# A change to a kernel

A Trainium2 kernel in raw Bass. Each change is traced through the code before it is run; then its result is given, and at the end why.

## The inputs

From the reference program:

~~~python
D_MODEL = 1024
BATCH = 1
SEQ = 512
DEPTH = 2
GRID_W = 64
CTX_LEN = 256
EPS = 1e-6
NEG_INF = -1e30
MIX_WIDTH = D_MODEL
A_GROUPS = 4
A_CHUNK = 128
A_WIDTH = MIX_WIDTH // 2
A_GDIM = A_WIDTH // A_GROUPS
B_HEADS = 8
B_WIDTH = MIX_WIDTH - A_WIDTH
B_HDIM = B_WIDTH // B_HEADS
NA_ROWS = 8
NA_COLS = 16
NA_QCB = NA_COLS
NA_KCB = 2 * NA_COLS
C_HEADS = 16
C_KV_HEADS = 4
C_HDIM = D_MODEL // C_HEADS
C_QBLOCK = 128
ROPE_THETA = 10000.0
D_FF = 2816
CONV_W = 3
N_EVEN = (DEPTH + 1) // 2
N_ODD = DEPTH // 2
IN_AB = 2 * A_WIDTH + 3 * B_WIDTH
IN_C = (C_HEADS + 2 * C_KV_HEADS) * C_HDIM
HEAD_DIM = 64
MLA_HEADS = 6
MLA_NOPE = 64
MLA_ROPE = 32
MLA_V = 64
MLA_QK = MLA_NOPE + MLA_ROPE
Q_LORA = 256
KV_LORA = 128
SWA_HEADS = 6
SWA_KV_HEADS = 2
SWA_GROUP = SWA_HEADS // SWA_KV_HEADS
WINDOW = 128
SB_HEADS = 4
BLOCK = 128
NUM_BUCKETS = 32
MAX_DISTANCE = 128
MLA_WIDTH = MLA_HEADS * MLA_V
SWA_WIDTH = SWA_HEADS * HEAD_DIM
SB_WIDTH = SB_HEADS * HEAD_DIM
def setup_inputs(seed=0):
    out = dict(first_inputs(seed))
    for name, value in second_inputs(seed + 1).items():
        if name != "x":
            out[name + "_2"] = value
    return out
def setup_inputs(seed=0):
    import zlib
    import numpy as np
    out = dict(_drawn_inputs(seed))
    spreads = {}
    factors = {'a_b_s': 2.946,
     'a_v_g': 5.291,
     'b_rpb': 5.953,
     'c_q_g': 8.0,
     'c_k_g': 8.0,
     'conv_b': 5.393,
     'q_a_norm_2': 8.0,
     'mla_q_norm_2': 8.0,
     'mla_k_norm_2': 8.0,
     'swa_q_norm_2': 7.894,
     'swa_k_norm_2': 8.0,
     'sinks_2': 200.0,
     'rel_bias_2': 2.862}
    for name, (base, spread) in spreads.items():
        noise = np.random.default_rng([zlib.crc32(name.encode()), seed]).standard_normal(out[name].shape)
        drawn = base * np.exp(spread * noise) if base else spread * noise
        out[name] = __import__('jax').numpy.asarray(drawn.astype(out[name].dtype))
    for name, factor in factors.items():
        out[name] = (out[name] * factor).astype(out[name].dtype)
    return out
~~~

## The kernel

This version passes the check below. Parts that the changes do not touch are left out, as marked.

~~~python
from contextlib import ExitStack
import numpy as np
import concourse.bass as bass
from concourse import mybir
F32 = mybir.dt.float32
F32R = mybir.dt.float32r
I32 = mybir.dt.int32
ALU = mybir.AluOpType
ACT = mybir.ActivationFunctionType
AX_X = mybir.AxisListType.X
P = 128
D = 1024
KT = D // P
TX = 512
TC = 256
T0 = TX + TC
# ... lines 17 to 34 left out
               ("kv_a", 2), ("out_norm", 16), ("conv", 2 * 44 * 4), ("freq", 1), ("half", 1)):
    COLS[_n] = NCOL
    NCOL += _k
def parts(T):
# ... lines 39 to 45 stand in the diff
        self.K, self.sem = K, K.sem
        self.base, self.c_next = dict(K.total), len(K.chunks)
        for name, n in self.counts().items():
            K.total[name] = K.total.get(name, 0) + n
        K.phases.append(self)
    def counts(self):
        return {}
    def at(self, name, n=0):
        return self.base.get(name, 0) + n
# ... lines 55 to 65 left out
    def drained(self, eng):
        for s in range(6):
            eng.wait_ge(self.sem[f"out_free{s}"], self.at(f"out_free{s}"))
        for s in ("qn_ready", "o_done", "st_done"):
            eng.wait_ge(self.sem[s], self.at(s))
    def take(self, pe, T, i):
        R = self.ring(T)
        if i == 0:
            self.drained(pe)
# ... lines 75 to 86 left out
    def dve(self, e): pass
    def pool(self, e): pass
def add_chunk(K, src, a, b, used):
    K.chunks.append((src, a, b, used))
def up_chunk(K, w, col, used, n=P):
# ... lines 92 to 94 left out
def load_chunk(K, sp, c, n=0, src=None):
    if c < K.loaded or c >= len(K.chunks):
        return
    K.loaded = c + 1
    own, a, b, _ = K.chunks[c]
    src = own if src is None else src
    if c >= RAW:
        sp.wait_ge(K.sem["w_lo"], c - RAW + 1 + n * LC)
    dst = K.raw[:, c % RAW, 0:a * b].rearrange("p (a b) -> p a b", a=a)
    sp.dma_start(dst, src).then_inc(K.sem[f"raw_in{c % RAW}"], 16)
def split_hi(K, act, c, n=0):
    if c >= len(K.chunks):
        return
    _, a, b, _ = K.chunks[c]
# ... lines 109 to 112 left out
def split_lo(K, pool, c, n=0):
    if c >= len(K.chunks):
        return
    _, a, b, _ = K.chunks[c]
    pool.wait_ge(K.sem["w_hi"], c + 1 + n * LC)
    pool.tensor_tensor(K.wlo[:, c % HL, 0:a * b], K.raw[:, c % RAW, 0:a * b],
                       K.whi[:, c % HL, 0:a * b].bitcast(F32), ALU.subtract).then_inc(K.sem["w_lo"], 1)
def chunk_ops(K, pe, c, n=0):
    pe.wait_ge(K.sem["w_lo"], c + 1 + n * LC)
    _, a, b, _ = K.chunks[c]
# ... lines 123 to 128 left out
class Start(Phase):
    def counts(self):
        return {"silu_ready": 1, "const_in": 16 * (len(self.K.consts) + 2), "rpb_in": 16, "first_in": 32}
    def sp(self, e):
        K = self.K
        e.dma_start(K.cols[:, :], K.io["cols"]).then_inc(K.sem["first_in"], 16)
        e.dma_start(K.ones[:, :], K.io["ones"]).then_inc(K.sem["first_in"], 16)
    def act(self, e):
        K = self.K
        xT, cT = K.io["xT"], K.io["ctxT"]
        e.dma_start(K.h[:, :, 0:TX], xT.rearrange("(k p) t -> p k t", p=P)).then_inc(K.sem["const_in"], 16)
        e.dma_start(K.h[:, :, TX:T0], cT.rearrange("(k p) t -> p k t", p=P)).then_inc(K.sem["const_in"], 16)
        for dst, src in K.consts:
            e.dma_start(dst, src).then_inc(K.sem["const_in"], 16)
        e.dma_start(K.rpb_rows, K.io["rpb"].unsqueeze(1).to_broadcast([120, GRID, P])).then_inc(K.sem["rpb_in"], 16)
        c = COLS["c"]
        e.wait_ge(K.sem["first_in"], 32)
        e.activation(K.silu_c[:, 0:24], K.cols[:, c:c + 24], ACT.Silu).then_inc(self.sem["silu_ready"], 1)
    def dve(self, e):
        e.wait_ge(self.K.sem["first_in"], 32)
        e.wait_ge(self.sem["silu_ready"], self.at("silu_ready", 1))
    def pe(self, e):
        e.wait_ge(self.K.sem["first_in"], 32)
class Begun(Phase):
    def loaded(self, e):
        e.wait_ge(self.K.sem["const_in"], 16 * (len(self.K.consts) + 2))
# ... lines 155 to 158 left out
    def pool(self, e):
        self.loaded(e)
        for c in range(HL):
            split_lo(self.K, e, c)
    def dve(self, e):
        self.loaded(e)
        e.tensor_scalar(self.K.negsink, self.K.sinks, -1.0, None, ALU.mult).then_inc(self.K.sem["dve_step"], 1)
        e.wait_ge(self.K.sem["dve_step"], self.K.step())
    def pe(self, e):
        self.loaded(e)
class Ada:
    def __init__(self, K, tasks):
        self.K, self.tasks, self.t0 = K, tasks, K.ada_tasks
        K.ada_tasks += len(tasks)
    def load(self, sp, i, q, n=0):
        K, t = self.K, self.t0 + i
# ... lines 175 to 180 left out
    def acc(self, dve, i, q, n=0):
        K, t = self.K, self.t0 + i
# ... lines 183 to 188 left out
        for v, (ccol, _) in enumerate(self.tasks[i]):
# ... lines 190 to 196 left out
    def sums(self, pe, i, n=0):
        K, t = self.K, self.t0 + i
        pe.wait_ge(K.sem["ada_used"], 8 * (t + 1) + n * 16)
        if t > 0:
            pe.wait_ge(K.sem["ada_read"], t + n * 2)
# ... lines 202 to 206 left out
    def finish(self, dve, i, n=0):
        K, t = self.K, self.t0 + i
        dve.wait_ge(K.sem["ada_ready"], t + 1 + n * 2)
        b = COLS["b_ada"] + 8 * t
        for v, (_, dst) in enumerate(self.tasks[i]):
            ins = dve.tensor_tensor(K.mod[:, bass.ds(dst + n * 16, 8)], K.p_ada[:, v * 8:v * 8 + 8],
                                    K.cols[:, bass.ds(b + n * 16, 8)], ALU.add)
        ins.then_inc(K.sem["ada_read"], 1)
class AdaOnly(Phase):
    def __init__(self, K, tasks):
        super().__init__(K)
        self.ada = Ada(K, tasks)
# ... lines 219 to 223 left out
    def dve(self, e):
        for i in range(len(self.ada.tasks)):
            for q in range(8):
                self.ada.acc(e, i, q)
            self.ada.finish(e, i)
# ... lines 229 to 231 left out
def newton(ph, e, total, r, tmp, T, i, n=1):
    K = ph.K
    e.scalar_tensor_tensor(out=tmp, in0=total, scalar=n * EPS, in1=r, op0=ALU.add, op1=ALU.mult).then_inc(ph.free(T, i), 1)
    e.wait_ge(ph.free(T, i), ph.is_read(T, i))
    e.scalar_tensor_tensor(out=tmp, in0=tmp, scalar=-0.5 / n, in1=r, op0=ALU.mult, op1=ALU.mult).then_inc(K.sem["dve_step"], 1)
    e.wait_ge(K.sem["dve_step"], K.step())
    e.scalar_tensor_tensor(out=r, in0=tmp, scalar=1.5, in1=r, op0=ALU.add, op1=ALU.mult).then_inc(K.sem["dve_step"], 1)
    e.wait_ge(K.sem["dve_step"], K.step())
class Norm(Phase):
    def __init__(self, K, T, post, pre):
        self.T, self.post, self.pre = T, post, pre
        self.norm_y = post is not None and post[0][0] is not None
        self.sums = self.norm_y + (pre is not None)
        super().__init__(K)
        self.y_read = K.y_read if post is not None else None
# ... lines 247 to 258 left out
        K, T = self.K, self.T
# ... lines 260 to 266 left out
    def act(self, e):
        K, T = self.K, self.T
        if self.norm_y:
            self.squares(e, 0, K.y, self.y_read)
        if self.pre is not None:
            self.squares(e, self.sums - 1, K.h, self.h_there)
            for k in range(8):
                e.wait_ge(self.sem["xm_full"], self.at("xm_full", k + 1))
                e.activation(K.xhi[:, k, 0:T], K.t2[:, k % 2, 0:T], ACT.Copy).then_inc(self.sem["xm_hi"], 1)
    def pe(self, e):
        K, T = self.K, self.T
# ... lines 278 to 288 left out
    def dve(self, e):
        K, T = self.K, self.T
        for s, _ in enumerate(parts(T)):
            if self.post is not None:
# ... lines 293 to 298 left out
                ins.then_inc(K.sem["dve_step"], 1)
                e.wait_ge(K.sem["dve_step"], K.step())
            if self.pre is not None:
                g, _, scale = self.pre[s]
                e.scalar_tensor_tensor(
                    out=K.coef[:, 16 * s + 8:16 * s + 16], in0=K.mod[:, scale:scale + 8],
                    scalar=1.0, in1=K.cols[:, g:g + 8], op0=ALU.add, op1=ALU.mult).then_inc(K.sem["dve_step"], 1)
                e.wait_ge(K.sem["dve_step"], K.step())
# ... lines 307 to 313 left out
                    e.tensor_tensor(K.t2[:, k % 2, 0:T], src, K.rstd[:, 0:T], ALU.mult).then_inc(K.sem["dve_step"], 1)
                    e.wait_ge(K.sem["dve_step"], K.step())
# ... lines 316 to 327 left out
                    e.wait_ge(self.sem["x_ready"], self.at("x_ready", k - 1))
                e.tensor_tensor(K.t2[:, k % 2, 0:T], K.h[:, k, 0:T], K.rstd[:, 0:T], ALU.mult).then_inc(K.sem["dve_step"], 1)
                e.wait_ge(K.sem["dve_step"], K.step())
# ... lines 331 to 336 left out
    def pool(self, e):
        K, T = self.K, self.T
        if self.pre is not None:
            for k in range(8):
                e.wait_ge(self.sem["xm_hi"], self.at("xm_hi", k + 1))
                e.tensor_tensor(K.xlo[:, k, 0:T], K.t2[:, k % 2, 0:T], K.xhi[:, k, 0:T].bitcast(F32),
                                         ALU.subtract).then_inc(self.sem["x_ready"], 1)
class Proj(Phase):
    def __init__(self, K, T, w, jobs, x_wait=None, tasks=()):
        self.T, self.x_wait = T, x_wait
        self.half = T // P // 2
        self.products = []
        c = len(K.chunks)
        for job in jobs:
            col, n, tok, _ = job
            own = tuple(range(c, c + (n // P if n > P else 1)))
            c += len(own)
            self.products += [(job, t, own) for t in ((0, self.half) if tok else (None,))]
        super().__init__(K)
        self.ada = Ada(K, list(tasks))
        self.c0 = len(K.chunks)
        for i, ((col, n, tok, _), t, own) in enumerate(self.products):
            if t:
                continue
            cols = list(range(col, col + n, P))
            if len(own) == 2 and own[0] % HL == HL - 1:
                cols.reverse()
            for a in cols:
                up_chunk(K, w, a, self.base.get("out_ready", 0) + i + (2 if tok else 1), min(n, P))
        self.n = len(K.chunks) - self.c0
# ... lines 367 to 377 left out
    def two(self, w, own, k):
# ... lines 379 to 381 left out
        step = abs(s[1] - s[0])
        return w[:, min(s):min(s) + step + 1:step, k * P:(k + 1) * P]
    def pe(self, e):
        K, T = self.K, self.T
        for i, ((_, n, _, _), tok, own) in enumerate(self.products):
# ... lines 387 to 413 left out
        for i, ((_, n, _, read), tok, own) in enumerate(self.products):
# ... lines 415 to 424 left out
    def dve(self, e):
        for i in range(self.n):
            for g, q in self.rows_at(i):
                self.ada.acc(e, g, q)
                if q == 7:
                    self.ada.finish(e, g)
    def pool(self, e):
        for i in range(self.n):
            split_lo(self.K, e, self.c0 + i + HL)
class Ffn(Phase):
    def __init__(self, K, T, w_up, w_down, a_col, g_col, conv, tasks):
        self.T, self.w_up, self.w_down, self.a_col, self.g_col, self.conv = T, w_up, w_down, a_col, g_col, conv
        super().__init__(K)
        self.ada = Ada(K, tasks)
        self.c0 = len(K.chunks)
        out0 = self.base.get("out_ready", 0)
        for j in range(GRP + 1):
            if j < GRP:
                for q in range(4):
                    up_chunk(K, w_up, self.up_col(j, q), out0 + self.up_tile(j, q) + 1)
            if j > 0:
                for q in range(2):
                    add_chunk(K, w_down[(2 * (j - 1) + q) * P:(2 * j - 1 + q) * P, :].rearrange("p (a n) -> p a n", a=1),
                              1, D, out0 + self.down_tile(j, 7) + 1)
        K.y_read = lambda e, k: e.wait_ge(self.free(T, self.down_tile(GRP, k)), self.is_read(T, self.down_tile(GRP, k)))
# ... lines 450 to 500 left out
        K = self.K
# ... lines 502 to 533 left out
        K, T = self.K, self.T
# ... lines 535 to 542 left out
                            e.wait_ge(self.sem["x_ready"], self.at("x_ready", k - 7))
# ... lines 544 to 563 left out
    def act(self, e):
        K, T = self.K, self.T
        def body(e, j, n):
            for i in range(2) if j < GRP else ():
# ... lines 568 to 580 left out
                if self.conv is not None:
                    e.wait_ge(self.free(T, t), self.is_read(T, t) + self.free_n(n))
                    e.activation(K.t2[:, i, 0:T], K.t2[:, i, 0:T], ACT.Silu).then_inc(self.sem["gate"], 1)
# ... lines 584 to 591 left out
    def dve(self, e):
        K, T = self.K, self.T
        def body(e, j, n):
            ada = self.ada if self.has_ada(j) else None
            for i in range(2) if j < GRP else ():
                for q in (2 * i, 2 * i + 1):
# ... lines 598 to 612 left out
                    elif q % 2:
                        e.wait_ge(self.sem["gate"], self.at("gate", 2 * j + i + 1 + n * 4))
                        e.tensor_tensor(K.t1[:, i, 0:T], self.slot(T, t - 1), K.t2[:, i, 0:T], ALU.mult).then_inc(self.sem["prod"], 1)
                        e.wait_ge(self.sem["prod"], self.at("prod", 2 * j + i + 1 + n * 4))
                        e.sem_inc(K.sem[f"out_free{(t - 1) % self.ring(T)}"], 1)
                        e.sem_inc(K.sem[f"out_free{t % self.ring(T)}"], 1)
# ... lines 619 to 639 left out
        ins.then_inc(self.K.sem["dve_step"], 1)
        e.wait_ge(self.K.sem["dve_step"], self.steps0 + 4 * j + q + 1 + n * 8)
    def pool(self, e):
        K, T = self.K, self.T
        def body(e, j, n):
            for i in range(2) if j < GRP else ():
                for q in (2 * i, 2 * i + 1):
                    split_lo(K, e, self.up_chunk_of(j, q) + HL, n)
                if self.conv is not None:
                    e.wait_ge(self.sem["gate"], self.at("gate", 2 * j + i + 1 + n * 4))
                    e.tensor_tensor(K.t1[:, i, 0:T], K.t1[:, i, 0:T], K.t2[:, i, 0:T], ALU.mult).then_inc(self.sem["prod"], 1)
                e.wait_ge(self.sem["act_hi"], self.at("act_hi", 2 * j + i + 1 + n * 4))
                e.tensor_tensor(K.alo[:, j % 2, i, 0:T], K.t1[:, i, 0:T],
                                         K.ahi[:, j % 2, i, 0:T].bitcast(F32), ALU.subtract).then_inc(self.sem["act_lo"], 1)
            if j > 0:
                for q in range(2):
                    split_lo(K, e, self.down_chunk_of(j, q) + HL, n)
        self.run(e, body)
class Gmlp(Phase):
# ... lines 659 to 662 left out
    def dve(self, e):
        K = self.K
        self.drained(e)
# ... lines 666 to 668 left out
        ins.then_inc(K.sem["dve_step"], 1)
        e.wait_ge(K.sem["dve_step"], K.step())
# ... lines 671 to 674 left out
        e.reciprocal(K.bag[:, :, 1], K.bag[:, :, 1]).then_inc(K.sem["dve_step"], 1)
        e.wait_ge(K.sem["dve_step"], K.step())
# ... lines 677 to 689 left out
        K = self.K
# ... lines 691 to 693 left out
        K = self.K
# ... lines 695 to 701 left out
class Split(Phase):
    def __init__(self, K, srcs, T, ready, first=0):
        self.srcs, self.T, self.first, self.ready = srcs, T, first, ready
        super().__init__(K)
    def counts(self):
        return {"mix_hi": len(self.srcs), "mix_lo": len(self.srcs)}
    def act(self, e):
        K, T = self.K, self.T
        self.drained(e)
        e.wait_ge(self.sem[self.ready], self.at(self.ready))
        for i, src in enumerate(self.srcs):
            e.activation(K.xhi[:, self.first + i, 0:T], src, ACT.Copy).then_inc(self.sem["mix_hi"], 1)
    def pool(self, e):
        K, T = self.K, self.T
        for i, src in enumerate(self.srcs):
            e.wait_ge(self.sem["mix_hi"], self.at("mix_hi", i + 1))
            e.tensor_tensor(K.xlo[:, self.first + i, 0:T], src, K.xhi[:, self.first + i, 0:T].bitcast(F32),
                                     ALU.subtract).then_inc(self.sem["mix_lo"], 1)
class Head:
    def __init__(self, q, k, v, scale, units, out, bias=None, load=None, prepare=None, diag=False, sink=None,
                 negsink=None):
        self.q, self.k, self.v, self.scale, self.units, self.out = q, k, v, scale, units, out
        self.bias, self.load, self.prepare, self.diag = bias, load, prepare, diag
        self.sink, self.negsink = sink, negsink
class Attn(Phase):
    def __init__(self, K, heads):
        self.heads, self.pt = heads, K.pt
        wide = max(len(u) for hd in heads for u in hd.units) > 4
        self.lead, self.bank = (1, 1024) if wide else (2, BANK)
        self.nb = self.lead + 1
        self.units = [(h, t) for h, hd in enumerate(heads) for t in range(len(hd.units))]
        self.tb = [0]
        for h, t in self.units:
            self.tb.append(self.tb[-1] + (len(heads[h].units[t]) + 3) // 4)
        super().__init__(K)
        self.e0, self.ada_read = K.e_loads, K.ada_tasks
        K.e_loads += sum(hd.load is not None for hd in heads)
# ... lines 739 to 764 left out
    def sp(self, e):
        K, i = self.K, self.e0
        self.ahead(e)
        for h, hd in enumerate(self.heads):
# ... lines 769 to 772 left out
            else:
                self.drained(e)
                e.wait_ge(self.sem["nm_ready"], self.at("nm_ready"))
            e.wait_ge(K.sem["ada_read"], self.ada_read)
            e.wait_ge(self.sem["rpb_in"], self.at("rpb_in"))
            e.wait_ge(self.sem["bias_kept"], self.at("bias_kept"))
# ... lines 779 to 781 left out
    def pe(self, e):
        K = self.K
        self.drained(e)
        e.wait_ge(self.sem["mix_lo"], self.at("mix_lo"))
# ... lines 786 to 805 left out
        def values(h, part, of):
# ... lines 807 to 814 left out
            if full:
                todo = [(kt, b, 0, nq, i == 0, i == len(hd.units[0]) - 1) for i, (kt, b) in enumerate(hd.units[0])]
            elif hd.diag:
                last = len(hd.units) - 1
                todo = [(kt, b, kt * P, nq, i == 0, i == last) for i, (kt, b) in enumerate(hd.units[-1])]
            else:
                todo = [(kt, b, t * P, (t + 1) * P, i == 0, i == len(blocks) - 1)
                        for t, blocks in enumerate(hd.units) for i, (kt, b) in enumerate(blocks)]
# ... lines 823 to 828 left out
        for u, (h, t) in enumerate(self.units):
            if u + self.lead < len(self.units):
                scores(u + self.lead)
            if h > 0:
                values(h - 1, t, len(self.heads[h].units))
            transposes(u)
# ... lines 835 to 840 stand in the diff
            e.wait_ge(self.sem["nm_ready"], self.at("nm_ready", u + 1))
            if u >= self.nb:
                e.wait_ge(self.sem["t_ready"], self.at("t_ready", self.tb[u - self.nb + 1]))
# ... lines 844 to 847 left out
        def copies(u):
# ... lines 849 to 852 left out
            for i, b in enumerate(range(0, len(blocks), 4)):
# ... lines 854 to 875 left out
    def dve(self, e):
        K = self.K
        self.drained(e)
        loads = [self.e0]
        def top(u):
# ... lines 881 to 883 left out
            if t == 0 and hd.load is not None:
# ... lines 885 to 887 left out
                if hd.prepare is not None:
                    hd.prepare(e, i % 2).then_inc(K.sem["dve_step"], 1)
                    e.wait_ge(K.sem["dve_step"], K.step())
            nm = self.stat(0, u)
            if hd.bias is not None:
                bias = hd.bias(t, (loads[0] - 1) % 2)
                n = bias.shape[-1]
                e.tensor_tensor(self.s(u)[:, 0:n], self.s(u)[:, 0:n], bias, ALU.add).then_inc(K.sem["dve_step"], 1)
                e.wait_ge(K.sem["dve_step"], K.step())
            if hd.diag:
                n = self.width(u)
                e.tensor_tensor(self.s(u)[:, n - P:n], self.s(u)[:, n - P:n], K.causal[:, :],
                                ALU.add).then_inc(K.sem["dve_step"], 1)
                e.wait_ge(K.sem["dve_step"], K.step())
            e.tensor_reduce(nm, self.s(u), AX_X, ALU.max).then_inc(K.sem["dve_step"], 1)
            e.wait_ge(K.sem["dve_step"], K.step())
# ... lines 904 to 907 left out
        def normal(u):
            h, _ = self.units[u]
            total, r = self.stat(1, u), self.stat(2, u)
            e.wait_ge(self.sem["p_exp"], self.at("p_exp", u + 1))
            if self.heads[h].sink is not None:
                e.tensor_tensor(total, total, self.stat(3, u), ALU.add).then_inc(K.sem["dve_step"], 1)
                e.wait_ge(K.sem["dve_step"], K.step())
            e.reciprocal(r, total).then_inc(K.sem["dve_step"], 1)
            e.wait_ge(K.sem["dve_step"], K.step())
            e.tensor_scalar(self.p(u), self.p(u), r, None, ALU.mult).then_inc(self.sem["p_ready"], 1)
        def outputs(h):
            out = self.heads[h].out
            if isinstance(out, tuple):
                i = sum(isinstance(x.out, tuple) for x in self.heads[:h + 1])
                e.wait_ge(self.sem["o_hi"], self.at("o_hi", i))
                e.tensor_tensor(out[1], self.o(h), out[0].bitcast(F32), ALU.subtract).then_inc(self.sem["o_done"], 1)
# ... lines 924 to 934 left out
class HeadNorm(Phase):
    def __init__(self, K, T, tiles, start=None, chunks=()):
        self.T, self.tiles, self.start = T, tiles, start
        self.rq, self.rtmp = K.rq, K.rtmp
        self.order = []
        for i in range(len(tiles) + 2):
            self.order += [(kind, j) for kind, j in (("tile", i), ("sum", i - 1), ("rot", i - 2))
                           if 0 <= j < len(tiles) and (kind != "rot" or tiles[j]["rope"])]
        self.place = {x: i for i, x in enumerate(self.order)}
        super().__init__(K)
        self.c0 = len(K.chunks)
        self.chunks = chunks
        for i, (w, col, n) in enumerate(chunks):
            up_chunk(K, w, col, self.base["out_ready"] + self.place["tile", i] + 1, n)
# ... lines 949 to 957 left out
        K, T = self.K, self.T
# ... lines 959 to 982 left out
    def act(self, e):
        K, T = self.K, self.T
        self.drained(e)
# ... lines 986 to 992 left out
            e.activation(K.t1[0:t["dst"].shape[0], j % 2, 0:T], t["dst"], ACT.Square).then_inc(self.sem["sq_ready"], 1)
# ... lines 994 to 1006 left out
    def dve(self, e):
        K, T = self.K, self.T
# ... lines 1009 to 1014 left out
            e.scalar_tensor_tensor(out=t["dst"], in0=t["dst"], scalar=t["gain"], in1=self.rq(j, T)[0:f],
                                            op0=ALU.mult, op1=ALU.mult).then_inc(self.sem["qn_ready"], 1)
        def rotate(j):
# ... lines 1018 to 1025 left out
            e.wait_ge(K.sem["dve_step"], K.step())
            e.wait_ge(self.sem["qc_ready"], self.at("qc_ready", j + 1))
            e.tensor_tensor(t["dst"][:, 0:TX], K.t2[0:f, j % 2, 0:TX], src, ALU.add).then_inc(self.free(T, i), 1)
# ... lines 1029 to 1033 left out
    def pool(self, e):
        K = self.K
        e.wait_ge(self.sem["cs_ready"], self.at("cs_ready"))
        for j in range(len(self.tiles) + 1):
            if j < len(self.tiles) and self.chunks:
                split_lo(K, e, self.c0 + j + HL)
            if j < len(self.tiles) and self.tiles[j]["rope"]:
                t = self.tiles[j]
                e.wait_ge(self.sem["qn_ready"], self.at("qn_ready", j + 1))
                if j >= 2:
                    e.wait_ge(self.free(self.T, self.place["rot", j - 2]), self.is_read(self.T, self.place["rot", j - 2]))
                e.tensor_tensor(K.t2[0:t["dst"].shape[0], j % 2, 0:TX], t["dst"][:, 0:TX], t["rope"][1], ALU.mult).then_inc(self.sem["qc_ready"], 1)
class GroupNorm(Phase):
    def __init__(self, K, groups):
        self.groups = groups
        super().__init__(K)
# ... lines 1050 to 1054 left out
    def act(self, e):
        K = self.K
        self.drained(e)
# ... lines 1058 to 1060 left out
        for g, (tiles, _, n) in enumerate(self.groups):
# ... lines 1062 to 1072 left out
        K = self.K
        seen = 0
        for g, (tiles, _, _) in enumerate(self.groups):
# ... lines 1076 to 1082 left out
    def dve(self, e):
        K = self.K
        for g, (tiles, gains, n) in enumerate(self.groups):
            e.wait_ge(self.sem["r0_ready"], self.at("r0_ready", g + 1))
            newton(self, e, self.slot(TX, g), K.rstd[:, 0:TX], K.t2[:, 1, 0:TX], TX, g, n)
            for t, gain in zip(tiles, gains):
                ins = e.scalar_tensor_tensor(out=t, in0=t, scalar=gain, in1=K.rstd[:, 0:TX], op0=ALU.mult, op1=ALU.mult)
            ins.then_inc(self.sem["gn_ready"], 1)
class Rope2(Phase):
    def __init__(self, K):
        self.pos, self.rtmp = K.pos_i, K.rtmp
        super().__init__(K)
    def counts(self):
        return {"ang_ready": 2, "cs_ready": 2}
    def dve(self, e):
        K = self.K
        self.drained(e)
# ... lines 1100 to 1110 left out
        e.tensor_copy(ang, self.pos[0:F, :]).then_inc(K.sem["dve_step"], 1)
        e.wait_ge(K.sem["dve_step"], K.step())
        e.tensor_scalar(ang, ang, f, None, ALU.mult).then_inc(K.sem["dve_step"], 1)
        e.wait_ge(K.sem["dve_step"], K.step())
        e.tensor_scalar(k, ang, 1 / two_pi, magic, ALU.mult, ALU.add).then_inc(K.sem["dve_step"], 1)
        e.wait_ge(K.sem["dve_step"], K.step())
        e.tensor_scalar(k, k, magic, None, ALU.subtract).then_inc(K.sem["dve_step"], 1)
        e.wait_ge(K.sem["dve_step"], K.step())
        e.scalar_tensor_tensor(out=ang, in0=k, scalar=-c1, in1=ang, op0=ALU.mult, op1=ALU.add).then_inc(K.sem["dve_step"], 1)
        e.wait_ge(K.sem["dve_step"], K.step())
        e.scalar_tensor_tensor(out=ang, in0=k, scalar=-c2, in1=ang, op0=ALU.mult, op1=ALU.add).then_inc(K.sem["dve_step"], 1)
        e.wait_ge(K.sem["dve_step"], K.step())
        e.scalar_tensor_tensor(out=r, in0=k, scalar=-c3, in1=ang, op0=ALU.mult, op1=ALU.add).then_inc(K.sem["dve_step"], 1)
        e.wait_ge(K.sem["dve_step"], K.step())
        e.tensor_scalar(ang, r, np.pi / 2, None, ALU.add).then_inc(K.sem["dve_step"], 1)
        e.wait_ge(K.sem["dve_step"], K.step())
        e.tensor_scalar(k, ang, pi, -two_pi, ALU.is_gt, ALU.mult).then_inc(K.sem["dve_step"], 1)
        e.wait_ge(K.sem["dve_step"], K.step())
        e.tensor_tensor(ang, ang, k, ALU.add).then_inc(K.sem["dve_step"], 1)
        e.wait_ge(K.sem["dve_step"], K.step())
        e.tensor_scalar(ang, ang, -pi, pi, ALU.max, ALU.min).then_inc(self.sem["ang_ready"], 1)
        e.tensor_scalar(r, r, -pi, pi, ALU.max, ALU.min).then_inc(self.sem["ang_ready"], 1)
    def act(self, e):
        K = self.K
        e.wait_ge(self.sem["ang_ready"], self.at("ang_ready", 2))
# ... lines 1136 to 1191 stand in the diff
    def sp(self, e):
        K = self.K
# ... lines 1194 to 1200 stand in the diff
        self.heads = heads
        self.units = [(h, t) for h in range(len(heads)) for t in range(4)]
        super().__init__(K)
    def counts(self):
        n = len(self.units)
        return dict(z_ready=n, st_abs=2 * n, st_e=n, st_nl=n, a_ready=n, lg_ready=n, st_exp=n,
                    so_ready=len(self.heads), st_used=n, st_done=len(self.heads))
# ... lines 1208 to 1221 left out
    def pe(self, e):
        K, n = self.K, len(self.units)
        self.drained(e)
        for i in range(n + 3):
            if i < n:
                h, t = self.units[i]
                q, k, _, _ = self.heads[h]
# ... lines 1229 to 1234 left out
            if i >= 3:
# ... lines 1236 to 1243 left out
                ins.then_inc(self.sem["st_used"], 1)
                if t == 3:
                    e.wait_ge(self.sem["st_used"], self.at("st_used", u + 1))
                    e.sem_inc(self.sem["so_ready"], 1)
            if 2 <= i < n + 2:
                u = i - 2
                h, t = self.units[u]
                q, k, _, _ = self.heads[h]
# ... lines 1252 to 1261 left out
    def act(self, e):
        n = len(self.units)
        self.drained(e)
        for i in range(n + 2):
            if i >= 2:
                u = i - 2
                e.wait_ge(self.sem["lg_ready"], self.at("lg_ready", u + 1))
                if u >= 3:
                    e.wait_ge(self.sem["st_used"], self.at("st_used", u - 2))
# ... lines 1271 to 1286 left out
    def dve(self, e):
        K, n = self.K, len(self.units)
        for i in range(n + 1):
            if i < n:
                d = self.st1(i)[:, self.width(i) - P:self.width(i)]
                e.wait_ge(self.sem["st_e"], self.at("st_e", i + 1))
                e.scalar_tensor_tensor(out=self.st1(i), in0=self.z(i), scalar=0.0, in1=self.st1(i), op0=ALU.max,
                                       op1=ALU.add).then_inc(K.sem["dve_step"], 1)
                e.wait_ge(K.sem["dve_step"], K.step())
                e.tensor_tensor(d, d, K.after[:, :], ALU.mult).then_inc(self.sem["st_nl"], 1)
            if i >= 1:
                u = i - 1
                d = self.a(u)[:, self.width(u) - P:self.width(u)]
                e.wait_ge(self.sem["a_ready"], self.at("a_ready", u + 1))
                e.tensor_tensor(d, d, K.before[:, :], ALU.add).then_inc(self.sem["lg_ready"], 1)
class MlaValues(Phase):
    def __init__(self, K, uq, ukv):
        self.uq, self.ukv = uq, ukv
        super().__init__(K)
    def counts(self):
        return dict(self.ring_counts(TX, 4), mw_in=32)
    def sp(self, e):
        K = self.K
        self.ahead(e)
        self.drained(e)
# ... lines 1312 to 1315 left out
        K = self.K
# ... lines 1317 to 1324 left out
        K = self.K
# ... lines 1326 to 1336 left out
def copy_to(dst, rows=slice(None), scale=1.0):
    return lambda e, src: e.activation(dst, src[rows], ACT.Copy, scale=scale)
def tokens_to(dst, col, func=ACT.Copy):
    return lambda e, src, t: e.activation(dst[:, t:t + src.shape[1], col:col + src.shape[2]], src, func)
class Keep:
    def pool_step(self):
        self.pool_steps += 1
        return self.pool_steps
    def step(self):
        self.steps += 1
        return self.steps
def build(nc, io, out, stop=None):
    K = Keep()
    K.nc, K.io, K.total, K.phases, K.chunks, K.ada_tasks, K.e_loads, K.steps = nc, io, {}, [], [], 0, 0, 0
    K.loaded = K.pool_steps = 0
    K.w_ada_rows = io["w_ada"].rearrange("g r n -> (g r) n")
    with ExitStack() as ctx:
        def sb(name, shape, dt=F32, to=ctx):
            return to.enter_context(nc.sbuf_tensor("s_" + name, shape, dt))
        K.sem = {n: ctx.enter_context(nc.semaphore(n)) for n in SEMS}
        psum = ctx.enter_context(nc.psum_tensor("psum", [P, 8, BANK], F32))
        K.pf = psum[:, :, :].rearrange("p b n -> p (b n)")
        K.p_ada = K.pf[:, 6 * BANK:6 * BANK + 16]
        K.h = sb("h", [P, KT, T0])
        K.raw = sb("raw", [P, RAW, CH])
        K.whi = sb("whi", [P, HL, CH], F32R)
        K.wlo = sb("wlo", [P, HL, CH], F32R)
        K.xhi = sb("xhi", [P, KT, T0], F32R)
        K.xlo = sb("xlo", [P, KT, T0], F32R)
        K.t1 = sb("t1", [P, 2, T0])
        K.t2 = sb("t2", [P, 2, T0])
        K.rstd = sb("rstd", [P, T0])
        K.ada_raw = sb("ada_raw", [P, 2, D])
        K.ada_acc = sb("ada_acc", [P, 2, D])
        K.cols = sb("cols", [P, NCOL])
        K.mod = sb("mod", [P, NMOD])
        K.coef = sb("coef", [P, 32])
        K.silu_c = sb("silu_c", [P, 24])
        K.ident = sb("ident", [P, P])
        K.ones = sb("ones", [P, P])
        K.mean_d = sb("mean_d", [P, P])
        K.causal = sb("causal", [P, P])
        K.eps = sb("eps", [P, 1])
        K.stat = sb("stat", [P, 16])
        K.bst = sb("bst", [P, 36])
        K.bag = sb("bag", [P, 6, 2])
        K.wmask = sb("wmask", [P, GRID])
        K.rot64, K.ones64, K.rot96 = sb("rot64", [P, P]), sb("ones64", [P, P]), sb("rot96", [P, P])
        K.above, K.after, K.before = sb("above", [P, P]), sb("after", [P, P]), sb("before", [P, P])
        K.small = sb("small", [P, 408])
        K.b_tab = K.small[:, 0:192].rearrange("p (h b) -> p h b", h=6)
        K.b_delta = K.small[:, 192:378].rearrange("p (h b) -> p h b", h=6)
        K.b_posq, K.posq_i = K.small[:, 378:382], K.small[:, 382:386].bitcast(I32)
# ... lines 1390 to 1397 left out
        K.consts = [(K.ident[:, :], io["ident"]),
                    (K.mean_d[:, :], io["mean_d"]), (K.causal[:, :], io["causal"]), (K.eps[:, :], io["eps"]),
                    (K.wmask[:, :], io["wmask"]), (K.rot64[:, :], io["rot64"]), (K.ones64[:, :], io["ones64"]),
                    (K.rot96[:, :], io["rot96"]), (K.above[:, :], io["above"]),
                    (K.after[:, :], io["after"]), (K.before[:, :], io["before"]),
                    (K.small[:, 0:192], io["rel_bias"].to_broadcast([P, 192])), (K.posq_i, io["pos_q"]),
                    (sinks, io["sinks"].to_broadcast([P, 12]))]
# ... lines 1405 to 1410 left out
        kT = at(3 * n, n).rearrange("p (g t) -> p g t", g=4)
        K.w_s, K.b_s = at(2 * n, 512), at(2 * n + 512, 512)
        K.consts += [(K.w_s, io["w_s"]), (K.b_s, io["b_s"].to_broadcast([P, 512]))]
# ... lines 1414 to 1420 stand in the diff
        ng2 = lambda l, i: COLS["norm_g_2"] + 8 * (3 * l + i)
        def x_ready(ph, e, k):
            e.wait_ge(ph.sem["x_ready"], ph.at("x_ready", k - 7))
# ... lines 1424 to 1429 left out
            ph = proj(T, w, [(m * P, P, False, copy_to(K.y[:, m, 0:T])) for m in range(8)], wait)
            K.y_read = lambda e, k: e.wait_ge(ph.free(T, k), ph.is_read(T, k))
        Start(K)
# ... lines 1433 to 1444 stand in the diff
        proj(T0, w_in, jobs, tasks=mods[2:5])
        Split(K, [K.sT[:, g, :] for g in range(4)], T0, "ya_done")
        rpb = K.rpb_rows
# ... lines 1448 to 1455 left out
        def na_prepare(e, b):
            v = ebuf[b].rearrange("p (j k) -> p j k", j=14)
            return e.scalar_tensor_tensor(out=v, in0=v, scalar=8.0, in1=K.wmask[:, :].unsqueeze(1).to_broadcast([P, 14, 64]),
                                          op0=ALU.mult, op1=ALU.add)
# ... lines 1460 to 1468 left out
        for h in range(8):
            heads.append(Head(pair(qT, h, TX, T0), pair(kT, h, TX, T0),
                              lambda kt, h=h: K.vtok[:, 4 + kt, h * 64:h * 64 + 64],
# ... lines 1472 to 1480 stand in the diff
        Norm(K, T0, [(ng(0, 1), L0X + 16, None), (ng(0, 1), L0C + 16, None)],
             [(ng(0, 2), L0X + 24, L0X + 32), (ng(0, 2), L0C + 24, L0C + 32)])
        if stop == "a0":
            return finish(K, nc, out)
        Ffn(K, T0, io["w_up"][0], io["w_down"][0], 0, DFF, COLS["conv"],
# ... lines 1486 to 1498 left out
        Load(K, [(cos1, io["cos1"]), (sin1, io["sin1"]), (K.pos_i, io["pos"].to_broadcast([P, TX]))])
# ... lines 1500 to 1504 left out
        w_qkv = io["w_qkv_c"]
        HeadNorm(K, T0, [tile1(kT1[:, g, :], COLS["kg"], rope1) for g in range(2)],
                 lambda ph, e: e.wait_ge(ph.sem["x_ready"], ph.at("x_ready")), [(w_qkv, D + g * P, P) for g in range(2)])
        proj(T0, w_qkv, [(D + 256, 256, True, tokens_to(v1, 0))])
# ... lines 1509 to 1511 left out
        heads = []
        for h in range(16):
            g = QC[h] // 4
# ... lines 1515 to 1523 stand in the diff
            return finish(K, nc, out)
        Ffn(K, TX, io["w_up"][1], io["w_down"][1], 0, DFF, COLS["conv"] + 8 * NF, [((16, M2[0] + 8 * g),) for g in range(9)])
        Norm(K, TX, [(ng(1, 3), L1X + 40, None)], [(ng2(0, 0), M2[0], M2[0] + 8)])
# ... lines 1527 to 1536 left out
        tiles96 = [at(3456 + TX * i, TX)[0:96] for i in range(4)] + [at(14848, TX)[0:96], K.ada_acc[0:96, 0, TX:D]]
        t2f = K.t2[:, :, :].rearrange("p a t -> p (a t)")
# ... lines 1539 to 1541 left out
        K.pos_i, K.rtmp, K.pt = K.ada_acc[:, 0, 0:TX].bitcast(I32), K.ada_acc[:, 1, 0:TX], [
            pt2, K.ada_raw[:, :, :].rearrange("p a (b q) -> p (a b) q", b=2)]
        K.rq = lambda j, T: K.rstd[:, 0:TX] if j % 2 == 0 else K.ada_acc[:, 1, TX:D]
        rope2 = (K.rot96[0:96, 0:96], cos2, sin2)
        def swa_load(a):
            return lambda b: [(K.t2[64 * r:64 * r + 64, b, 0:TX], K.bias_dram[a, 64 * r:64 * r + 64, :]) for r in range(2)]
# ... lines 1548 to 1568 left out
        def mixer2(l):
# ... lines 1570 to 1615 left out
            w_out(TX, io["w_out2"][l], lambda ph, e, k: e.wait_ge(ph.sem["mix_lo"], ph.at("mix_lo", k - 7)))
        for l in range(2):
            m = M2[l]
            Ffn(K, TX, io["w_gu1"][l], io["w_dn1"][l], DFF, 0, None,
# ... lines 1620 to 1627 left out
            Ffn(K, TX, io["w_gu2"][l], io["w_dn2"][l], DFF, 0, None, [])
            Norm(K, TX, [(None, m + 64, 0.5)], [(ng2(1, 0), M2[1], M2[1] + 8)] if l == 0 else None)
        finish(K, nc, out)
class Load(Phase):
    def __init__(self, K, what):
# ... lines 1633 to 1648 stand in the diff
        super().__init__(K)
        self.c0 = len(K.chunks)
        for g in range(4):
            up_chunk(K, w, g * P, self.base["out_ready"] + g + 1)
# ... lines 1653 to 1677 left out
    def dve(self, e):
        K = self.K
        for g in range(4):
            e.wait_ge(self.free(T0, g), self.is_read(T0, g))
            e.tensor_tensor(K.sT[:, g, :], K.sT[:, g, :], K.t1[:, g % 2, :], ALU.mult).then_inc(self.sem["ya_done"], 1)
    def pool(self, e):
        for g in range(4):
            split_lo(self.K, e, self.c0 + g + HL)
class Store(Phase):
    def __init__(self, K, out, T):
        self.out_ap, self.T = out, T
        super().__init__(K)
# ... lines 1690 to 1694 left out
def finish(K, nc, out):
    Store(K, out, out.shape[1])
    with nc.Block() as block:
        @block.sync
        def _(sp):
# ... lines 1700 to 1702 left out
        def _(pe):
# ... lines 1704 to 1706 left out
        def _(act):
# ... lines 1708 to 1710 left out
        def _(dve):
# ... lines 1712 to 1714 left out
        def _(pool):
            for ph in K.phases:
                ph.pool(pool)
def lay_out(a):
# ... lines 1719 to 1770 left out
    io = dict(
# ... lines 1772 to 1786 left out
def kernel(**inputs):
# ... lines 1788 to 1791 left out
    io = {name: nc.dram_tensor(name, a.shape, mybir.dt.from_np(a.dtype), kind="ExternalInput").ap()
# ... lines 1793 to 1797 left out
~~~

## The check

Each version is built for the chip and then run in the instruction-level simulator with its race detector on. The run must end, and the outputs must be finite and agree with the reference within bounds. A version can fail by a data race, a semaphore race, a deadlock, NaN or inf, wrong values, a read of memory that it has not written, or a refusal by the build. The simulator fills memory that was never written with NaN and refuses most reads of bytes that still belong to an earlier tile.

## Change 1, to the kernel above

~~~diff
--- before.py
+++ after.py
@@ -39,7 +39,7 @@
     return [(0, TX)] if T == TX else [(0, TX), (TX, TC)]
 EXTRA_SEMS = ["qn_ready", "qc_ready", "gn_ready", "ang_ready", "cs_ready", "bias_ready", "bias_kept", "z_ready",
               "st_abs", "st_e", "st_nl", "a_ready", "lg_ready", "st_exp", "so_ready", "st_done", "mw_in", "rpb_in",
-              "first_in", "pool_step", "st_used"]
+              "first_in", "pool_step", "st_used", "table_in"]
 AREA = 4 * 4 * T0 + 3072
 class Phase:
     def __init__(self, K):
@@ -835,6 +835,7 @@
         values(len(self.heads) - 1, 0, 1)
     def act(self, e):
         self.drained(e)
+        e.wait_ge(self.sem["bias_kept"], self.at("bias_kept"))
         def exp(u):
             h, t = self.units[u]
             hd = self.heads[h]
@@ -1136,56 +1137,80 @@
         for t in (K.cosT, K.sinT):
             e.activation(t, t, ACT.Sin).then_inc(self.sem["cs_ready"], 1)
 class BiasTable(Phase):
-    def __init__(self, K, heads):
-        self.pos, self.heads, self.ada_read = K.pos_i, heads, K.ada_tasks
+    def __init__(self, K, heads, places, on_dve=False):
+        self.pos, self.heads, self.ada_read, self.places, self.on_dve = K.pos_i, heads, K.ada_tasks, places, on_dve
         super().__init__(K)
     def counts(self):
         return {"bias_ready": 1}
-    def pool(self, e):
-        K = self.K
-        self.drained(e)
-        rel, step = K.ada_raw[:, 1, TX:D], K.t2[:, 1, T0 - TX:T0]
-        e.wait_ge(K.sem["ada_read"], self.ada_read)
-        e.wait_ge(self.sem["mix_lo"], self.at("mix_lo"))
-        posf, posq, tab, delta, acc = K.b_posf, K.b_posq, K.b_tab, K.b_delta, K.b_acc
-        d = np.arange(129)
-        large = 16 + (np.log(np.maximum(d, 1) / 16).astype(np.float32) / np.float32(np.log(8)) * 16).astype(int)
-        bucket = np.where(d < 16, d, np.minimum(large, 31))
-        least = [int(np.argmax(bucket >= b)) for b in range(32)]
+    def distances(self, e, name, count):
+        K = self.K
+        rel, own = self.places[0:2]
+        posf, posq, tab, delta = K.b_posf, K.b_posq, K.b_tab, K.b_delta
         e.tensor_copy(posf, self.pos[:, :])
-        e.tensor_copy(posq, K.posq_i[:, :]).then_inc(K.sem["pool_step"], 1)
-        e.wait_ge(K.sem["pool_step"], K.pool_step())
+        e.tensor_copy(posq, K.posq_i[:, :]).then_inc(K.sem[name], 1)
+        e.wait_ge(K.sem[name], count())
         e.tensor_tensor(delta, tab[:, :, 1:32], tab[:, :, 0:31], ALU.subtract)
-        own = step
         for t in range(4):
             p = max(t - 1, 0)
             e.tensor_scalar(own[:, t * P:(t + 1) * P], posf[:, t * P:(t + 1) * P], -1.0, posq[:, t:t + 1], ALU.mult, ALU.add)
             ins = e.tensor_scalar(rel[:, t * P:(t + 1) * P], posf[:, p * P:(p + 1) * P], -1.0, posq[:, t:t + 1],
                                   ALU.mult, ALU.add)
-        ins.then_inc(K.sem["pool_step"], 1)
-        e.wait_ge(K.sem["pool_step"], K.pool_step())
+        ins.then_inc(K.sem[name], 1)
+        e.wait_ge(K.sem[name], count())
         v = lambda x: x.rearrange("p (t k) -> p t k", t=4)
         later = K.after[:, :].unsqueeze(1).to_broadcast([P, 4, P])
-        e.tensor_tensor(rel, rel, own, ALU.subtract).then_inc(K.sem["pool_step"], 1)
-        e.wait_ge(K.sem["pool_step"], K.pool_step())
-        e.tensor_tensor(v(rel), v(rel), later, ALU.mult).then_inc(K.sem["pool_step"], 1)
-        e.wait_ge(K.sem["pool_step"], K.pool_step())
-        e.tensor_tensor(rel, rel, own, ALU.add).then_inc(K.sem["pool_step"], 1)
-        e.wait_ge(K.sem["pool_step"], K.pool_step())
+        e.tensor_tensor(rel, rel, own, ALU.subtract).then_inc(K.sem[name], 1)
+        e.wait_ge(K.sem[name], count())
+        e.tensor_tensor(v(rel), v(rel), later, ALU.mult).then_inc(K.sem[name], 1)
+        e.wait_ge(K.sem[name], count())
+        e.tensor_tensor(rel, rel, own, ALU.add).then_inc(K.sem[name], 1)
+        e.wait_ge(K.sem[name], count())
         for i, h in enumerate(self.heads):
-            e.tensor_scalar(acc[i], rel, 0.0, tab[:, h, 0:1], ALU.mult, ALU.add).then_inc(K.sem["pool_step"], 1)
+            ins = e.tensor_scalar(self.places[3][i], rel, 0.0, tab[:, h, 0:1], ALU.mult, ALU.add)
+        ins.then_inc(K.sem[name], 1)
+        e.wait_ge(K.sem[name], count())
+    def least(self):
+        d = np.arange(129)
+        large = 16 + (np.log(np.maximum(d, 1) / 16).astype(np.float32) / np.float32(np.log(8)) * 16).astype(int)
+        bucket = np.where(d < 16, d, np.minimum(large, 31))
+        return [int(np.argmax(bucket >= b)) for b in range(32)]
+    def dve(self, e):
+        if not self.on_dve:
+            return
+        K = self.K
+        e.wait_ge(self.sem["x_ready"], self.at("x_ready"))
+        self.distances(e, "dve_step", K.step)
+        rel, mask, _, acc = self.places
+        for b, least in list(enumerate(self.least()))[1:]:
+            e.tensor_scalar(mask, rel, float(least), None, ALU.is_ge).then_inc(K.sem["dve_step"], 1)
+            e.wait_ge(K.sem["dve_step"], K.step())
+            for i, h in enumerate(self.heads):
+                ins = e.scalar_tensor_tensor(out=acc[i], in0=mask, scalar=K.b_delta[:, h, b - 1:b], in1=acc[i],
+                                             op0=ALU.mult, op1=ALU.add)
+            ins.then_inc(K.sem["dve_step"], 1)
+            e.wait_ge(K.sem["dve_step"], K.step())
+        e.sem_inc(self.sem["bias_ready"], 1)
+    def pool(self, e):
+        if self.on_dve:
+            return
+        K = self.K
+        self.drained(e)
+        e.wait_ge(K.sem["ada_read"], self.ada_read)
+        e.wait_ge(self.sem["mix_lo"], self.at("mix_lo"))
+        self.distances(e, "pool_step", K.pool_step)
+        rel, step, mask, acc = self.places
+        for b, least in list(enumerate(self.least()))[1:]:
+            e.tensor_scalar(mask, rel, float(least), None, ALU.is_ge).then_inc(K.sem["pool_step"], 1)
             e.wait_ge(K.sem["pool_step"], K.pool_step())
-            for b in range(1, 32):
-                e.tensor_scalar(step, rel, float(least[b]), delta[:, h, b - 1:b], ALU.is_ge,
-                                ALU.mult).then_inc(K.sem["pool_step"], 1)
+            for i, h in enumerate(self.heads):
+                e.tensor_scalar(step, mask, K.b_delta[:, h, b - 1:b], None, ALU.mult).then_inc(K.sem["pool_step"], 1)
                 e.wait_ge(K.sem["pool_step"], K.pool_step())
-                ins = e.tensor_tensor(acc[i], acc[i], step, ALU.add)
-                ins.then_inc(self.sem["pool_step"] if (i, b) != (len(self.heads) - 1, 31) else self.sem["bias_ready"], 1)
-                if (i, b) != (len(self.heads) - 1, 31):
-                    e.wait_ge(K.sem["pool_step"], K.pool_step())
+                e.tensor_tensor(acc[i], acc[i], step, ALU.add).then_inc(K.sem["pool_step"], 1)
+                e.wait_ge(K.sem["pool_step"], K.pool_step())
+        e.sem_inc(self.sem["bias_ready"], 1)
 class BiasKeep(Phase):
-    def __init__(self, K, heads):
-        self.heads = heads
+    def __init__(self, K, heads, tables):
+        self.heads, self.tables = heads, tables
         super().__init__(K)
     def counts(self):
         return {"bias_kept": 16 * len(self.heads)}
@@ -1194,7 +1219,7 @@
         self.ahead(e)
         e.wait_ge(self.sem["bias_ready"], self.at("bias_ready"))
         for i, h in enumerate(self.heads):
-            e.dma_start(K.bias_dram[h], K.b_acc[i]).then_inc(K.sem["bias_kept"], 16)
+            e.dma_start(K.bias_dram[h], self.tables[i]).then_inc(K.sem["bias_kept"], 16)
         e.wait_ge(self.sem["bias_kept"], self.at("bias_kept", 16 * len(self.heads)))
 class Stick(Phase):
     def __init__(self, K, heads):
@@ -1414,7 +1439,8 @@
         acc_flat = K.ada_acc[:, :, :].rearrange("p a n -> p (a n)")
         ebuf = [K.t2[:, :, :].rearrange("p a t -> p (a t)")[:, 0:896], acc_flat[:, 0:896]]
         K.b_posf, K.pos_i = acc_flat[:, 896:1408], acc_flat[:, 1408:1920].bitcast(I32)
-        K.b_acc = [K.ada_raw[:, h // 2, h % 2 * TX:(h % 2 + 1) * TX] for h in range(3)]
+        b_acc = [K.ada_raw[:, h // 2, h % 2 * TX:(h % 2 + 1) * TX] for h in range(3)]
+        b_places = (K.ada_raw[:, 1, TX:D], K.t2[:, 1, T0 - TX:T0], K.b_posf, b_acc)
         K.rpb_rows = nc.dram_tensor("rpb_rows", [120, GRID, P], F32).ap()
         K.bias_dram = nc.dram_tensor("bias_table", [6, P, 512], F32).ap()
         ng = lambda l, i: COLS["norm_g"] + 8 * (4 * l + i)
@@ -1433,12 +1459,16 @@
         mods = [((0, L0X + 8 * g), (8, L0C + 8 * g)) for g in range(12)]
         AdaOnly(K, mods[0:2])
         Begun(K)
+        Load(K, [(K.pos_i, io["pos"].to_broadcast([P, TX]))])
         Norm(K, T0, None, [(ng(0, 0), L0X, L0X + 8), (ng(0, 0), L0C, L0C + 8)])
         w_in = io["w_in_ab"]
         proj(T0, w_in, [(512 + g * 256, 256, True, tokens_to(K.vtok, g * 256, ACT.Gelu_apprx_tanh)) for g in range(2)],
              x_ready)
+        first_table = [at(4 * n, TX)]
+        BiasTable(K, [0], (K.t2[:, 0, 0:TX], K.t2[:, 1, 0:TX], None, first_table), on_dve=True)
         Gmlp(K)
         U(K, w_in)
+        BiasKeep(K, [0], first_table)
         jobs = [(1024 + g * P, P, False, copy_to(qT[:, g, :])) for g in range(4)]
         jobs += [(1536 + g * P, P, False, copy_to(kT[:, g, :])) for g in range(4)]
         jobs += [(2048 + g * 256, 256, True, tokens_to(K.vtok, g * 256)) for g in range(2)]
@@ -1472,9 +1502,9 @@
                               0.125, [[(0, 0), (1, 1)]] * 2,
                               tuple(pair(x[:, 4:8, :], h, TX, T0) for x in (K.xhi, K.xlo))))
         Load(K, [(K.pos_i, io["pos"].to_broadcast([P, TX]))])
-        BiasTable(K, range(3))
+        BiasTable(K, range(1, 3), b_places)
         Attn(K, heads)
-        BiasKeep(K, range(3))
+        BiasKeep(K, range(1, 3), b_acc)
         def mixed(ph, e, k):
             e.wait_ge(ph.sem["o_done"], ph.at("o_done"))
         w_out(T0, io["w_out_ab"], mixed)
@@ -1515,9 +1545,9 @@
             heads.append(Head(pair(qT1, h, 0, TX), pair(kT1, g, 0, T0),
                               lambda kt, g=g: v1[:, kt, g * 64:g * 64 + 64], 0.125, [[(b, b) for b in range(6)]] * 4,
                               tuple(pair(x, h, 0, TX) for x in (K.xhi, K.xlo))))
-        BiasTable(K, range(3, 6))
+        BiasTable(K, range(3, 6), b_places)
         Attn(K, heads)
-        BiasKeep(K, range(3, 6))
+        BiasKeep(K, range(3, 6), b_acc)
         w_out(TX, io["w_out_c"], mixed)
         Norm(K, TX, [(ng(1, 1), L1X + 16, None)], [(ng(1, 2), L1X + 24, L1X + 32)])
         if stop == "a1":
@@ -1633,16 +1663,16 @@
         self.what, self.tasks = what, K.ada_tasks
         super().__init__(K)
     def counts(self):
-        return {"const_in": 16 * len(self.what)}
+        return {"table_in": 16 * len(self.what)}
     def sp(self, e):
         self.ahead(e)
         self.drained(e)
         e.wait_ge(self.sem["h_ready"], self.at("h_ready"))
         e.wait_ge(self.K.sem["ada_read"], self.tasks)
         for dst, src in self.what:
-            e.dma_start(dst, src).then_inc(self.K.sem["const_in"], 16)
+            e.dma_start(dst, src).then_inc(self.K.sem["table_in"], 16)
     def _wait(self, e):
-        e.wait_ge(self.sem["const_in"], self.at("const_in", 16 * len(self.what)))
+        e.wait_ge(self.sem["table_in"], self.at("table_in", 16 * len(self.what)))
     dve = pool = pe = _wait
 class U(Phase):
     def __init__(self, K, w):
~~~

### Trace

1. Hunks in order.
- `EXTRA_SEMS` gains `table_in`.
- `Attn.act` gains a wait on `bias_kept`.
- `BiasTable` takes `places` and `on_dve`. `distances` is shared, a `dve` body is new, and the `pool` body now runs the bucket loop outside the head loop with a mask buffer.
- `BiasKeep` takes its source tables.
- `b_acc` and `b_places` name slices of `ada_raw`, `t2` and `b_posf`.
- A `Load` of `pos_i` follows `Begun`. `BiasTable(K, [0], ..., on_dve=True)` sits before `Gmlp`, and `BiasKeep(K, [0], first_table)` after `U`.
- The later tables become `range(1, 3)` and `range(3, 6)`.
- `Load` counts `table_in` in place of `const_in`.

2. `table_in`. `Start` increments `const_in` from the ACT queue, and `Begun.loaded` waits for the absolute value `16 * (len(consts) + 2)`. A `Load` on SP that incremented `const_in` this early would share that count; the new name keeps them apart. `counts()` returns `table_in`, and the increment and `_wait` use the same name. The first Load has base 0 and waits for 16; the second has base 16 and waits for 32. Could the second Load's increment reach an engine still at its first wait? Its SP code waits for `ada_read` up to the tasks of `proj(..., tasks=mods[2:5])`, which DVE signals after its first wait and after PE's sums. PE and DVE have passed; pool has too, since PE's products need its `w_lo`. Ordered.

3. First Load's destination. `pos_i` is `acc_flat[:, 1408:1920]`, inside `ada_acc`. `AdaOnly(K, mods[0:2])` used that buffer. `Load.sp` waits `ada_read` for `self.tasks` = 2, and `finish` raises it only after PE's sums. So the DMA is behind the last reader. The first `proj` is given no tasks, so nothing overwrites `pos_i` before the DVE table. The later Ada writes come from DVE itself, after the table's last `dve_step` wait. The second `Load` refetches `pos_i` for `range(1, 3)`.

4. Does the early Load block SP? `drained` at that point compares with bases of 0, `h_ready` has base 0, and `ada_read` 2 needs only `AdaOnly`. The body of `ahead` is left out; with `c_next` 0, any chunk below `RAW` meets no `w_lo` wait in `load_chunk`. No cycle shows.

5. `BiasTable.dve` inputs. `b_tab`, `posq_i` and `after` are in `K.consts`, and DVE passed `Begun.loaded`. `pos_i` is covered by Load's `dve` wait. Scratch is `t2[:, 0, 0:512]` and `t2[:, 1, 0:512]`. Norm's readers of `t2` on other engines are ACT (`xm_hi`) and pool (`x_ready`, which waits for `xm_hi`). `e.wait_ge(self.sem["x_ready"], self.at("x_ready"))` has a base that includes all of Norm's, so both have finished. `t2` is free.

6. DVE steps. `posf`, then `posq` with an increment and wait. Delta and the four `own`/`rel` pairs, with the increment on the last. Then three waited updates of `rel`, and the table seed `rel*0 + tab`, waited. Loop b=1: mask, wait; `acc = mask*delta[:, 0, 0:1] + acc`, wait. b=16 and b=31 go the same way, using `delta` column 30 at the end; delta has 31 columns. Several producers share one later increment: the Trainium skill's VectorE page warns that a same-engine read needs a semaphore despite the DRAIN. Here the wait is on the last instruction of the group, and the PSUM page of the skill calls the ScalarE/VectorE/GpSimdE queues strict FIFO, so the earlier ones finish by then. Each `step()` has exactly one increment.

7. Operand legality. The int32 copy, the `[P,1]` fp32 scalars and `scalar_tensor_tensor` with SBUF inputs all start on partition 0. All inputs are in SBUF, so the one-PSUM-input rule is untouched.

8. `first_table = [at(4 * n, TX)]`. Does it collide with `vtok`, which Gmlp reads next? The placements of `vtok` and `p` are left out. From `AREA = 4 * 4 * T0 + 3072` and `kT` at `3*n`, with n matching 4*T0 = 3072, 4n is the last 3072 columns. `w_s` at 2n shows `qT`'s likely region. Wide attention needs two 768-column probability buffers and two transposed ones, of which one likely lies in that tail. The new wait in `Attn.act` also points to Attn's scratch there. The printed lines show no overlap with a live buffer before Attn.

9. Reader of the table. `BiasKeep.sp` waits `bias_ready` at 1, copies, and waits 16. `Attn.act`'s wait, base 16, precedes ACT's first exponential, so scratch cannot be overwritten under the DMA. SP reaches that BiasKeep before Attn, and its only producer is DVE ahead of Gmlp, so no circular wait arises. For layer 1 the base is 16 + 32 = 48, from the BiasKeep before it on SP.

10. `bias_ready` has two incrementing engines. DVE raises it to 1. Pool raises it to 2 only after `ada_read` at a count that DVE reaches later in its program. So the increments are ordered. BiasKeep then waits for 2, and for 3 in layer 1.

11. Pool body. `rel` = `ada_raw[:, 1, 512:1024]`; acc uses `ada_raw[:, 0, 0:512]`, `[0, 512:1024]` and `[1, 0:512]`; all disjoint. `mask` reuses `b_posf`, whose last read (forming `rel`) was waited for. `step` is the old `own`, last read by the waited `rel + own`. Per head: multiply, wait; add, wait. The next mask follows a wait. `sem_inc` on `bias_ready` follows the last `pool_step` wait, so it cannot run ahead.

12. `mask` now lives through the whole table during Attn. `ebuf[1]` is `acc_flat[:, 0:896]` and mask starts at 896; `ebuf[0]` ends at 896 of flat `t2` while `step` starts at 1024. Disjoint. Later Ada use of `ada_acc` follows Ada DMAs issued after `BiasKeep`, which waits for `bias_ready`.

13. Values. Mask times delta summed over 31 thresholds equals the old fused form. Rows 0, then 1–2, then 3–5 all reach `bias_dram`, each once.

14. Weighing. No printed line gives a race, cycle or uninitialised read. The riskiest new access is the DVE table at 4n, read by a DMA while other engines go on; `e.wait_ge(self.sem["bias_kept"], self.at("bias_kept"))` in `Attn.act` closes it, with the unseen buffer map as the residual doubt. The forecast is a pass.

Verdict before the run: it passes the check (chance of passing: 80 in 100).

### Result

The version passed the check.

## Why change 1 passed

A near version failed with a semaphore race:

~~~text
SemaphoreRace: SP (I-99) increments semaphore 100:const_in from 288 to 304 and is not ordered after Activation (I-15807)'s wait for it >= 288, which can be met by Activation (I-15785) (incremented it to 16), Activation (I-15786) (incremented it to 32), Activation (I-15787) (incremented it to 48), Activation (I-15788) (incremented it to 64), Activation (I-15789) (incremented it to 80), Activation (I-15790) (incremented it to 96), Activation (I-15791) (incremented it to 112), Activation (I-15792) (incremented it to 128), Activation (I-15793) (incremented it to 144), Activation (I-15794) (incremented it to 160), Activation (I-15795) (incremented it to 176), Activation (I-15796) (incremented it  [cut]
~~~

From that version to this one:

~~~diff
--- before.py
+++ after.py
@@ -40,5 +40,5 @@
 EXTRA_SEMS = ["qn_ready", "qc_ready", "gn_ready", "ang_ready", "cs_ready", "bias_ready", "bias_kept", "z_ready",
               "st_abs", "st_e", "st_nl", "a_ready", "lg_ready", "st_exp", "so_ready", "st_done", "mw_in", "rpb_in",
-              "first_in", "pool_step", "st_used"]
+              "first_in", "pool_step", "st_used", "table_in"]
 AREA = 4 * 4 * T0 + 3072
 class Phase:
@@ -1180,5 +1180,4 @@
         K = self.K
         e.wait_ge(self.sem["x_ready"], self.at("x_ready"))
-        e.wait_ge(self.sem["const_in"], self.at("const_in"))
         self.distances(e, "dve_step", K.step)
         rel, mask, _, acc = self.places
@@ -1665,5 +1664,5 @@
         super().__init__(K)
     def counts(self):
-        return {"const_in": 16 * len(self.what)}
+        return {"table_in": 16 * len(self.what)}
     def sp(self, e):
         self.ahead(e)
@@ -1672,7 +1671,7 @@
         e.wait_ge(self.K.sem["ada_read"], self.tasks)
         for dst, src in self.what:
-            e.dma_start(dst, src).then_inc(self.K.sem["const_in"], 16)
+            e.dma_start(dst, src).then_inc(self.K.sem["table_in"], 16)
     def _wait(self, e):
-        e.wait_ge(self.sem["const_in"], self.at("const_in", 16 * len(self.what)))
+        e.wait_ge(self.sem["table_in"], self.at("table_in", 16 * len(self.what)))
     dve = pool = pe = _wait
 class U(Phase):
~~~

The place most likely to break was the early `Load` of `pos_i`, placed right after `Begun`. ACT raises `const_in` sixteen at a time in `Start`, and engines wait for it in `Begun.loaded`. The near version let SP raise the same semaphore: its message says SP took `const_in` "from 288 to 304 and is not ordered after Activation (I-15807)'s wait for it >= 288". The Load's own waits (`h_ready`, `ada_read` and those of `drained`) put it after DVE's Ada work, but none of them follows that Activation wait or all the increments it counted. An increment from SP could therefore land while Activation had not yet passed its wait for 288.

The rule behind the message: an increment that a `>=` wait on that semaphore did not count, and that could fill the count in place of one that it did, must be ordered after the wait or after the increments that the wait counted. In this version `Load.counts`, `Load.sp` and `Load._wait` all name `table_in`, and the extra `const_in` wait in `BiasTable.dve` is gone. `const_in` is then raised by ACT alone, up to 288, and `table_in` by SP's Loads alone. DVE still waits for the DMA before it reads `pos_i`, through `dve = pool = pe = _wait`, which precedes `distances` in DVE's program.

The near version was refused by the simulator; what it would do on a chip is not run.

The trace in hindsight. Step 2 decided it: it names the shared count of `const_in` and the new name that separates it, though not the Activation wait that the message gives. The pass settles for the simulator the doubts that rested on left-out lines: the body of `ahead` in step 4, and in step 8 the place of `vtok` and Attn's scratch against `at(4 * n, TX)`, where the probability-buffer layout was a guess. Step 2's claim that pool and PE have passed the first `table_in` wait before the second Load also leaned on partly unprinted `Proj` code; the pass supports it.

To carry over. When a DMA load is moved early in a raw Bass kernel, check that its completion semaphore is not one that another engine still waits on from an earlier phase, unless the new increment is ordered after the increments that the wait counts; data ordering on the buffer does not by itself order the increment after that wait or after those increments.
